# A change to a kernel

A Trainium2 kernel in Tile. Each change is traced through the code before it is run; then its result is given, and at the end why.

## The inputs

From the reference program:

~~~python
D_MODEL = 1024
BATCH = 1
SEQ = 512
DEPTH = 1
CHUNK = 64
Q_BLOCK = 128
N_MEM = 256
EPS = 1e-6
SSD_HEADS = 16
SSD_HEAD_DIM = 64
SSD_D_INNER = SSD_HEADS * SSD_HEAD_DIM
SSD_GROUPS = 4
SSD_STATE = 128
SSD_CONV = 4
SSD_XBC = SSD_D_INNER + 2 * SSD_GROUPS * SSD_STATE
MLA_HEADS = 16
MLA_Q_RANK = 384
MLA_KV_RANK = 256
MLA_NOPE = 64
MLA_ROPE = 32
MLA_V = 64
ROPE_THETA = 10000.0
MIX_WIDTH = SSD_D_INNER + MLA_HEADS * MLA_V
IN_SSD = SSD_D_INNER + SSD_XBC + SSD_HEADS
IN_MLA = MLA_Q_RANK + MLA_KV_RANK + MLA_ROPE
IN_WIDTH = IN_SSD + IN_MLA
MEM_HEADS = 4
MEM_HEAD_DIM = D_MODEL // MEM_HEADS
D_FF = 2816
FFN_CONV = 3
kernel_name = "hybrid_ssd_mla_memory_convffn_block"
~~~

The reference program's inputs, by name, type and shape:

~~~text
x: float32 [1, 512, 1024]
mem: float32 [1, 256, 1024]
positions: int32 [1, 512]
norm_mix_w: float32 [1, 1024]
w_in: float32 [1, 1024, 3760]
ssd_conv_w: float32 [1, 4, 2048]
ssd_conv_b: float32 [1, 2048]
ssd_dt_bias: float32 [1, 16]
ssd_a_log: float32 [1, 16]
ssd_d: float32 [1, 16]
ssd_norm_w: float32 [1, 1024]
mla_q_norm_w: float32 [1, 384]
mla_w_q_up: float32 [1, 384, 1536]
mla_kv_norm_w: float32 [1, 256]
mla_w_kv_up: float32 [1, 256, 2048]
w_out: float32 [1, 2048, 1024]
norm_memx_w: float32 [1, 1024]
norm_mem_w: float32 [1, 1024]
w_mem_q: float32 [1, 1024, 1024]
w_mem_k: float32 [1, 1024, 1024]
w_mem_v: float32 [1, 1024, 1024]
w_mem_o: float32 [1, 1024, 1024]
norm_ffn_w: float32 [1, 1024]
w_ffn_up: float32 [1, 1024, 5632]
ffn_conv_w: float32 [1, 3, 5632]
ffn_conv_b: float32 [1, 5632]
w_ffn_down: float32 [1, 2816, 1024]
norm_final_w: float32 [1024]
~~~

## The kernel

This version passes the check below. Parts that the changes do not touch are left out, as marked.

~~~python
import numpy as np
import concourse.bass as bass
import concourse.tile as tile
from concourse import mybir
from concourse._compat import with_exitstack
F32 = mybir.dt.float32
F32R = mybir.dt.float32r
I32 = mybir.dt.int32
AF = mybir.ActivationFunctionType
ALU = mybir.AluOpType
AX = mybir.AxisListType
P = 128
T = 512
NT = T // P
D = 1024
KD = D // P
EPS = 1e-6
SSD_H, SSD_G, SSD_N = 16, 4, 128
HPG = SSD_H // SSD_G
GW = 256
MLA_H, QR, KVR, NOPE, ROPE, VD = 16, 384, 256, 64, 32, 64
QH = NOPE + ROPE
KROWS = QH + NT
C_X, C_B, C_C, C_DT = 1024, 2048, 2560, 3072
LATW = SSD_H + QR + KVR + ROPE
MEM_H, MEM_D, NMEM = 4, 256, 256
FF = 2816
FM = FF // P
MASK_NEG = -float(2 ** 100)
PLAN = ('z z z z d a l l b', 'l l d a i q0 k0 p1 q1 b p1 q2 k1 p1 q3 k2', 'p1 d a k3 p1 b p1', 'p1 d U p2 b p3 s S')
def shape_constants():
    t = np.arange(P)[:, None]
    l = np.arange(P)[None, :]
    cen = ((t > 63) & (t <= l)).astype(np.float32) - ((t > l) & (t <= 63))
    c = np.concatenate([t == l, t <= l, cen, t <= l, t > l, np.ones((P, P))], axis=1).astype(np.float32)
    m = np.zeros((NT, 2, T), np.float32)
    for j in range(NT):
        m[j, 0, j * P:j * P + 64] = 1.0
        m[j, 1, j * P + 64:(j + 1) * P] = MASK_NEG
    f = np.array([np.float32(1.0) / np.float32(np.float64(10000.0) ** np.float64(np.float32(i) / np.float32(ROPE)))
                  for i in range(0, ROPE, 2)], np.float32).reshape(1, ROPE // 2)
    return c, m, f
def two_pi_parts():
    rest, parts = 2.0 * np.pi, []
    for _ in range(3):
        e = int(np.floor(np.log2(rest))) - 11
        p = np.floor(rest / 2.0 ** e) * 2.0 ** e
        parts.append(float(p))
        rest -= p
    return parts
@with_exitstack
def tile_block(ctx, tc, x, mem, positions, norm_mix_w, w_in, ssd_conv_w, ssd_conv_b, ssd_dt_bias,
               ssd_a_log, ssd_d, ssd_norm_w, mla_q_norm_w, mla_w_q_up, mla_kv_norm_w, mla_w_kv_up,
               w_out, norm_memx_w, norm_mem_w, w_mem_q, w_mem_k, w_mem_v, w_mem_o, norm_ffn_w,
               w_ffn_up, ffn_conv_w, ffn_conv_b, w_ffn_down, norm_final_w, consts, masks, inv_freq,
               out):
    nc = tc.nc
    PS = bass.MemoryType.PSUM
    base = ctx.enter_context(tc.tile_pool(name="base", bufs=1))
    psum = ctx.enter_context(tc.tile_pool(name="psum", bufs=1, space=PS))
    dram = ctx.enter_context(tc.tile_pool(name="dram", bufs=1, space=bass.MemoryType.DRAM))
    def bank(tag, bufs):
        return psum.tile([P, 512], F32, name=tag, tag=tag, bufs=bufs)
    def acc_bank():
        return bank("acc", 3)
    def tr_bank():
        return bank("tr", 2)
    def s_bank():
        return bank("s", 2)
    def pv_bank():
        return bank("pv", 1)
    def f32(ap):
        return ap.bitcast(F32)
    def split(hi, lo, src, scale=None):
        if scale is None:
            first = nc.scalar.copy(hi, src)
            nc.vector.tensor_tensor(lo, src, f32(hi), ALU.subtract)
            return first.ins
        else:
            nc.scalar.activation(hi, src, AF.Copy, scale=scale)
            nc.vector.scalar_tensor_tensor(lo, src, scale, f32(hi), ALU.mult, ALU.subtract)
    def mm3(acc, lhs, rhs, first, last, more=False):
        (lh, ll), (rh, rl) = lhs, rhs
        nc.tensor.matmul(acc, lhsT=lh, rhs=rh, start=first, stop=False, skip_group_check=more)
        nc.tensor.matmul(acc, lhsT=lh, rhs=rl, start=False, stop=False, skip_group_check=more)
        nc.tensor.matmul(acc, lhsT=ll, rhs=rh, start=False, stop=last, skip_group_check=more)
    def tsl(t):
        return slice(t * P, (t + 1) * P)
    cst = base.tile([P, 2 * P], F32, name="cst")
    ident, tril = cst[:, 0:P], cst[:, P:2 * P]
    act_tiles = [base.tile([P, KD, T], F32R, name=f"A{i}", tag=f"A{i}", bufs=1) for i in "hl"]
    neg_half = base.tile([P, 1], F32, name="neg_half")
    nc.vector.memset(neg_half, -0.5)
    def transpose(dst, src):
        n = src.shape[0]
        nc.tensor.transpose(dst, src, ident[:n, :n])
    def row_tile(r, src):
        n = r.shape[-1]
        nc.sync.dma_start(r, src.broadcast_to([P, n]))
        return r
    def k4(shape, name, dt=F32):
        return base.tile(list(shape), dt, name=name, tag="k4", bufs=13)
    def k1(shape, name, dt=F32):
        return base.tile(list(shape), dt, name=name, tag="k1", bufs=8)
    def kx(shape, name, dt=F32):
        return base.tile(list(shape), dt, name=name, tag="kx", bufs=1)
    def small(shape, name, bufs=4, dt=F32):
        return base.tile(shape, dt, name=name, tag=name, bufs=bufs)
    def rstd_of(ss, n, tag=""):
        ms = small([P, 1], "ms" + tag, 2 if tag else 4)
        nc.vector.tensor_scalar(ms, ss, 1.0 / n, EPS, ALU.mult, ALU.add)
        rs = small([P, 1], "rs" + tag, 2 if tag else 4)
        nc.gpsimd.tensor_tensor(rs, ms, neg_half, ALU.pow)
        return rs
    def wload(src, a, b):
        raw = base.tile([P, a, b], F32, name="wr", tag="wr", bufs=3)
        nc.sync.dma_start(raw, src)
        return raw
    def wsplit(raw, halves=False):
        _, a, b = raw.shape
        hi = base.tile([P, a, b], F32R, name="wh", tag="wh", bufs=4)
        lo = base.tile([P, a, b], F32R, name="wl", tag="wl", bufs=4)
        if halves:
            nc.scalar.copy(hi, raw)
            nc.vector.tensor_tensor(lo[:, 0:a // 2], raw[:, 0:a // 2], f32(hi[:, 0:a // 2]), ALU.subtract)
            nc.gpsimd.tensor_tensor(lo[:, a // 2:], raw[:, a // 2:], f32(hi[:, a // 2:]), ALU.subtract)
        else:
            split(hi, lo, raw)
        return hi, lo
    def wpage(src, a, b):
        return wsplit(wload(src, a, b))
    def wcols(w, c0, n, k0=0):
        v = w[k0:k0 + D, c0:c0 + n].rearrange("(k p) c -> p k c", p=P)
        if n == P:
            hi, lo = wpage(v, KD, n)
            return [(hi[:, 4 * j:4 * j + 4], lo[:, 4 * j:4 * j + 4]) for j in range(2)]
        kn = 1024 // n
        return [wpage(v[:, kn * j:kn * j + kn], kn, n) for j in range(KD // kn)]
    def fm_pass(acc, pages, m, act, n0, n1):
        for k in range(KD):
            hi, lo = pages[k // 4]
            mm3(acc[:, n0:n1], (hi[:, k % 4, tsl(m)], lo[:, k % 4, tsl(m)]),
                (act[0][:, k, n0:n1], act[1][:, k, n0:n1]), k == 0, k == KD - 1)
    def gemm_fm(pages, m, act, n, evac):
        acc = acc_bank()[:, :n]
        fm_pass(acc, pages, m, act, 0, n)
        evac(acc)
    def gemm_tm(pages, t, act, n, evac, new=acc_bank, between=None):
        ah, al = act
        acc = new()[:, :n]
        for k in range(KD):
            if between and k == KD // 2:
                between()
            kn = KD // len(pages)
            hi, lo = pages[k // kn]
            mm3(acc, (ah[:, k, tsl(t)], al[:, k, tsl(t)]), (hi[:, k % kn], lo[:, k % kn]), k == 0, k == KD - 1)
        evac(acc)
    def sq_part(src, ss, junk, scale=1.0):
        nc.scalar.activation(junk, src, AF.Square, scale=scale, accum_out=ss)
    def ss_total(parts):
        ss = small([P, 1], "ss")
        nc.vector.tensor_reduce(ss, parts, axis=AX.X, op=ALU.add)
        return ss
    def norm_T(xn, src, wrow, hi, lo, t, ss=None, bank=tr_bank):
        if ss is None:
            ss = small([P, 1], "ss")
            nc.scalar.activation(xn, src, AF.Square, accum_out=ss)
        rs = rstd_of(ss, D)
        for j in range(2):
            h = slice(512 * j, 512 * (j + 1))
            nc.vector.scalar_tensor_tensor(xn[:, h], src[:, h], rs, wrow[:, h], ALU.mult, ALU.mult)
            ps = bank().rearrange("p (k t) -> p k t", k=4)
            for k in range(4):
                transpose(ps[:, k], xn[:, tsl(4 * j + k)])
            split(hi[:, 4 * j:4 * j + 4, tsl(t)], lo[:, 4 * j:4 * j + 4, tsl(t)], ps)
    def act_pair(tag, shape=(P, KD, T)):
        return [base.tile(list(shape), F32R, name=f"{tag}{i}", tag=f"{tag}{i}", bufs=1) for i in "hl"]
    def page(name):
        return base.tile([P, 2, T], F32R, name=name, tag="L", bufs=5)
    hT = act_tiles
    fcw = base.tile([P, 3, 2 * FM], F32, name="fcw")
    fcb = base.tile([P, 2 * FM], F32, name="fcb")
    scw = base.tile([P, 4, 16], F32, name="scw")
    cosb = base.tile([P, NT, ROPE], F32, name="cosb")
    sinb = base.tile([P, NT, ROPE], F32, name="sinb")
    dt = base.tile([P, NT, SSD_H], F32, name="dt")
    dec = base.tile([P, 3, NT, SSD_H], F32, name="dec")
    cenT = base.tile([P, NT, SSD_H], F32, name="cenT")
    acT = dram.tile([NT, SSD_H, P], F32, name="acT")
    memT_d = dram.tile([P, 2, KD, NMEM], F32, name="memT_d")
    x1_d = dram.tile([NT, P, D], F32, name="x1_d")
# ... lines 192 to 194 left out
    def lat_units(c0, n):
        box = {}
        def unit(t, between=None):
            gemm_tm(box["p"], t, hT, n, lambda a: nc.scalar.copy(lat[:, t, c0:c0 + n], a), between=between)
        return [lambda t=t, **kw: unit(t, **kw) for t in range(NT)], box
    lat0, lat0_box = lat_units(0, 256)
    nw = k4([1, D], "nw")
    nc.sync.dma_start(nw, norm_mix_w)
    xt = [k4([P, D], "x") for t in range(NT)]
    for h in range(2):
        nc.sync.dma_start(xt[0][:, 512 * h:512 * (h + 1)], x[0, tsl(0), 512 * h:512 * (h + 1)])
    nc.sync.dma_start(ident, consts[:, 0:P])
    raws = [wload(w_in[0][512 * j:512 * (j + 1), C_DT:C_DT + 256].rearrange("(k p) c -> p k c", p=P), 4, 256)
            for j in range(2)]
    for t in range(1, NT):
        nc.sync.dma_start(xt[t], x[0, tsl(t), :])
    nc.sync.dma_start(tril, consts[:, P:2 * P])
    ones = k1([1, P], "ones")
    nc.vector.memset(ones, 1.0)
    scb = base.tile([P, 16], F32, name="scb")
    drow = base.tile([P, SSD_H], F32, name="drow")
    wrow = []
    E_ = mybir.EngineType
    with tc.manual_schedule(engines={E_.PE, E_.Activation, E_.DVE}):
        spin = acc_bank()
        def keep_warm(n):
            for _ in range(n):
                nc.tensor.matmul(spin[:, 0:P], lhsT=ones, rhs=ones, start=True, stop=True)
# ... lines 223 to 231 left out
        nc.vector.scalar_tensor_tensor(ms0, sa, EPS, sb, ALU.add, ALU.add)
        nc.gpsimd.tensor_tensor(rs0, ms0, neg_half, ALU.pow)
        rstd = {0: rs0}
        ps_ = {}
        def sq(t):
            ss = small([P, 1], "ss")
            nc.scalar.activation(xns[t], xt[t], AF.Square, accum_out=ss)
            rstd[t] = rstd_of(ss, D)
        def tr(t):
            for j in range(2):
                h = slice(512 * j, 512 * (j + 1))
                nc.vector.scalar_tensor_tensor(xns[t][:, h], xt[t][:, h], rstd[t], wrow[j], ALU.mult, ALU.mult)
                ps = ps_[t, j] = (pv_bank() if (2 * t + j) % 3 == 2 else tr_bank()).rearrange("p (k t) -> p k t", k=4)
                for k in range(4):
                    transpose(ps[:, k], xns[t][:, tsl(4 * j + k)])
        def ev(t):
            for j in range(2):
                last = split(hT[0][:, 4 * j:4 * j + 4, tsl(t)], hT[1][:, 4 * j:4 * j + 4, tsl(t)], ps_[t, j])
            return last
# ... lines 251 to 260 left out
        def turn_next(t):
            tr(t)
            if t + 1 < NT and t > 1:
                sq(t + 1)
            return ev(t)
# ... lines 266 to 270 left out
    dcst = k4([P, 4 * P], "dcst")
    nc.sync.dma_start(dcst, consts[:, 2 * P:])
    nc.sync.dma_start(drow, ssd_d.broadcast_to([P, SSD_H]))
    W = NT * SSD_H
    dtw = k4([P, 16, 64], "dtw")
# ... lines 276 to 278 left out
    nc.scalar.activation(ea, alog, AF.Exp)
    nc.vector.tensor_scalar(ea, ea, -1.0, None, ALU.mult)
    dt_n = iter(range(1, 16))
    def dt_tile(name):
        return dtw[:, next(dt_n)].rearrange("p (t h) -> p t h", t=NT)
# ... lines 284 to 288 left out
    den = dt_tile("den")
    nc.vector.tensor_scalar(den, e, 2.0, None, ALU.add)
    nc.vector.reciprocal(den, den)
    sv = dt_tile("sv")
# ... lines 293 to 295 left out
    ser = dt_tile("ser")
    nc.vector.tensor_scalar(ser, s2, 1.0 / 19, None, ALU.mult)
    for i in range(17, 2, -2):
        nc.vector.scalar_tensor_tensor(ser, ser, 1.0 / i, s2, ALU.add, ALU.mult)
# ... lines 300 to 309 left out
    nc.vector.tensor_copy(act_, ps[0:W, 0:P])
    nc.sync.dma_start(acT.rearrange("t h l -> (t h) l"), act_)
    ps = s_bank()
    nc.tensor.matmul(ps[:, 0:W], lhsT=cen, rhs=adt2, start=True, stop=True)
# ... lines 314 to 318 left out
    cw = k4([16, 5, P], "cw")
    nc.sync.dma_start(cw[:, 0:4], ssd_conv_w[0].rearrange("k (m p) -> m k p", p=P))
    nc.sync.dma_start(cw[:, 4], ssd_conv_b[0].rearrange("(m p) -> m p", p=P))
    ps = tr_bank()
    for k in range(5):
        transpose(ps[:, k * 16:(k + 1) * 16], cw[:, k])
    nc.vector.tensor_scalar(scw.rearrange("p k m -> p (k m)"), ps[:, 0:64], 0.5, None, ALU.mult)
    nc.vector.tensor_scalar(scb, ps[:, 64:80], 0.5, None, ALU.mult)
    fw = k4([2 * FM, 4, P], "fw")
    nc.sync.dma_start(fw[:, 0:3], ffn_conv_w[0].rearrange("k (m p) -> m k p", p=P))
    nc.sync.dma_start(fw[:, 3], ffn_conv_b[0].rearrange("(m p) -> m p", p=P))
    ps = tr_bank()
    psv = ps[:, 0:4 * 2 * FM].rearrange("p (k m) -> p k m", k=4)
    for k in range(4):
        transpose(psv[:, k], fw[:, k])
    nc.vector.tensor_scalar(fcw[:, :, 0:FM], psv[:, 0:3, 0:FM], 0.5, None, ALU.mult)
    nc.vector.tensor_copy(fcw[:, :, FM:], psv[:, 0:3, FM:])
    nc.vector.tensor_scalar(fcb[:, 0:FM], psv[:, 3, 0:FM], 0.5, None, ALU.mult)
    nc.vector.tensor_copy(fcb[:, FM:], psv[:, 3, FM:])
    rot = k4([P, 6, 64], "rot")
    pi_ = rot[:, 5, 0:NT].bitcast(I32)
    nc.sync.dma_start(pi_, positions[0].rearrange("(t p) -> p t", p=P))
    pf = rot[:, 0, 0:NT]
    nc.vector.tensor_copy(pf, pi_)
# ... lines 343 to 347 left out
    nc.vector.tensor_scalar(kk, ang, float(1.0 / (2 * np.pi)), magic, ALU.mult, ALU.add)
    nc.vector.tensor_scalar(kk, kk, magic, None, ALU.subtract)
    khi = rot[:, 4].rearrange("p (t f) -> p t f", t=NT).bitcast(F32R)
    split(khi, klo, kk)
# ... lines 352 to 356 left out
    nc.vector.scalar_tensor_tensor(kk, ang, -1.0, ang, ALU.mult, ALU.min)
    nc.vector.tensor_scalar(kk, kk, float(np.pi / 2), None, ALU.add)
    nc.scalar.activation(sinb[:, :, H2:], ang, AF.Sin)
    nc.scalar.activation(cosb[:, :, 0:H2], kk, AF.Sin)
    nc.vector.tensor_copy(cosb[:, :, H2:], cosb[:, :, 0:H2])
    nc.vector.tensor_scalar(sinb[:, :, 0:H2], sinb[:, :, H2:], -1.0, None, ALU.mult)
    mrow = row_tile(k4([P, D], "mrow"), norm_mem_w)
    mT = base.tile([P, 2, KD, NMEM], F32R, name="mT", tag="Bh", bufs=1)
    for s in range(2):
        mr = k4([P, D], "mr")
        nc.sync.dma_start(mr, mem[0, tsl(s), :])
        norm_T(k4([P, D], "xn"), mr, mrow, mT[:, 0], mT[:, 1], s)
    nc.sync.dma_start(memT_d, f32(mT))
    yS = act_pair("B")
    def conv_silu(acc, m, i):
        cb_ = cu[i]
        u, th = cb_[:, 0], cb_[:, 1]
        nc.scalar.activation(u, acc, AF.Identity, scale=scw[:, 3, m:m + 1], bias=scb[:, m:m + 1])
        for s in (1, 2, 3):
            nc.vector.scalar_tensor_tensor(u[:, s:], acc[:, :T - s], scw[:, 3 - s, m:m + 1], u[:, s:],
                                           ALU.mult, ALU.add)
        nc.scalar.activation(th, u, AF.Tanh)
        nc.vector.scalar_tensor_tensor(th, th, 1.0, u, ALU.add, ALU.mult)
        return th
    def to_rows(src):
        ps = tr_bank().rearrange("p (t f) -> p t f", t=NT)
        for t in range(NT):
            transpose(ps[:, t], src[:, tsl(t)])
        return ps
    grp = [dict() for _ in range(SSD_G)]
    BC = {"B": [], "C": []}
    cu, Br, xrow, Ms, xss = [], [], [], [], []
    def new(lst, shape, name, dt=F32):
        lst.append(k4(shape, name, dt))
# ... lines 391 to 397 left out
    zrow = base.tile([P, NT, GW], F32, name="zrow", tag="L", bufs=5)
# ... lines 399 to 416 left out
    def bc_unit(g, which):
        st = grp[g]
        def evac(acc):
            v = conv_silu(acc, (8 if which == "B" else 12) + g, which == "C")
            st[which] = BC[which][g % 2]
            split(st[which][:, 0], st[which][:, 1], v)
            st["v"] = v
        gemm_fm(wcols(w_in[0], (C_B if which == "B" else C_C) + P * g, P), 0, hT, T, evac)
    def bc_rows(g, which):
        st = grp[g]
        if which == "B":
            st["Br"] = Br[g % 2]
            split(st["Br"][:, 0], st["Br"][:, 1], to_rows(st["v"]))
    def x_unit(g, j):
        st = grp[g]
        if j == 0:
            st["x"] = xrow[g % 2]
            st["xp"] = wcols(w_in[0], C_X + GW * g, GW)
        def evac(acc):
            st["v"] = conv_silu(acc, 2 * g + j, j)
        gemm_fm(st["xp"], j, hT, T, evac)
    def x_rows(g, j):
        nc.scalar.copy(grp[g]["x"][:, :, tsl(j)], to_rows(grp[g]["v"]))
    def z_unit(g, t):
        st = grp[g]
        if t == 0:
            st["z"] = zrow
            st["zp"] = wcols(w_in[0], GW * g, GW)
            st["gw"] = row_tile(gw[g % 2], ssd_norm_w[:, g * GW:(g + 1) * GW])
        def evac(acc):
            zt = st["z"][:, t]
            nc.scalar.activation(zt, acc, AF.Tanh, scale=0.5)
            nc.vector.scalar_tensor_tensor(zt, zt, 1.0, acc, ALU.add, ALU.mult)
        gemm_tm(st["zp"], t, hT, GW, evac)
    def xbc_units(g):
        return [(lambda w=w: bc_unit(g, w), lambda w=w: bc_rows(g, w)) for w in "BC"] + \
               [(lambda j=j: x_unit(g, j), lambda j=j: x_rows(g, j)) for j in range(2)]
    def bch(a, n=64):
        return a.unsqueeze(2).broadcast_to([P, HPG, n])
    def h3(a):
        return a.rearrange("p (h d) -> p h d", h=HPG)
    def ssd_a(g, c):
        st, hs = grp[g], slice(g * HPG, (g + 1) * HPG)
        B, C = st["B"], st["C"]
        b = (g * NT + c) % 2
        E = aE[:, b]
        nc.gpsimd.dma_start(E, acT[c, hs, :].unsqueeze(0).broadcast_to([P, HPG, P]))
        cb = s_bank()[:, 0:P]
        mm3(cb, (B[:, 0, tsl(c)], B[:, 1, tsl(c)]), (C[:, 0, tsl(c)], C[:, 1, tsl(c)]), True, True)
# ... lines 466 to 472 left out
        M = Ms[b]
        split(M[:, 0], M[:, 1], E)
        xr = h3(st["x"][:, c])
        nc.gpsimd.tensor_tensor(xd[:, 0], xr, bch(dt[:, c, hs]), ALU.mult)
        nc.gpsimd.tensor_tensor(xd[:, 1], xd[:, 0], bch(dec[:, 1, c, hs]), ALU.mult)
        xs = xss[b]
        split(xs[:, 0], xs[:, 1], xd.rearrange("p i h d -> p i (h d)"))
        xD = xDs[b]
        nc.gpsimd.tensor_tensor(xD, xr, bch(drow[:, hs]), ALU.mult)
        st[c] = (M, xs, xD)
    def ssd_b(g, c):
# ... lines 484 to 486 left out
        if c:
            yo = s_bank()[:, 0:GW]
            S = st["S"][1]
            mm3(yo, (C[:, 0, tsl(c)], C[:, 1, tsl(c)]), S, True, True)
            nc.vector.tensor_tensor(y1, h3(yo), bch(dec[:, 0, c, hs]), ALU.mult)
            nc.gpsimd.tensor_tensor(xD, xD, y1, ALU.add)
        if c < NT - 1:
            sn = s_bank()[:, 0:GW]
# ... lines 495 to 498 left out
            else:
                raw = st["S"][0]
                nc.gpsimd.tensor_tensor(h3(raw), h3(raw), bch(dec[:, 2, c, hs]), ALU.mult)
                nc.vector.tensor_tensor(raw, sn, raw, ALU.add)
            split(Shl[0], Shl[1], raw)
# ... lines 504 to 516 left out
        nc.scalar.activation(y, y, AF.Copy, scale=rs)
        nc.gpsimd.tensor_tensor(y, y, st["gw"], ALU.mult)
        st["y", c] = y
    def ssd_d(g, c):
        y = grp[g].pop(("y", c))
        ps = tr_bank()[:, 0:GW].rearrange("p (k t) -> p k t", k=2)
        for k in range(2):
            transpose(ps[:, k], y[:, tsl(k)])
        split(yS[0][:, 2 * g:2 * g + 2, tsl(c)], yS[1][:, 2 * g:2 * g + 2, tsl(c)], ps)
    LT = []
    def lat_init():
        LT.extend(k4([P, 2, T], "lt", F32R) for _ in range(3))
        LT.extend(page("lt") for _ in range(2))
        qkl = k4([P, 1024], "qkl")
        box["qw"], box["kvw"] = row_tile(qkl[:, 0:QR], mla_q_norm_w), row_tile(qkl[:, QR:QR + KVR], mla_kv_norm_w)
        box["ln"] = qkl[:, QR + KVR:]
        nc.vector.tensor_scalar(box["qw"], box["qw"], float(QH) ** -0.5, None, ALU.mult)
        x4 = k4([P, 4, 256], "xo")
        xo.extend(x4[:, i] for i in range(3))
        box["lnk"] = [gw[0], x4[:, 3]]
    def lat_norm(t, o, n, w, l0, l1, ln):
        ss = small([P, 1], "ssl", 2)
        src = lat[:, t, SSD_H + o:SSD_H + o + n]
        nc.scalar.activation(ln, src, AF.Square, accum_out=ss)
        rs = rstd_of(ss, n, "l")
        nc.vector.scalar_tensor_tensor(ln, src, rs, w, ALU.mult, ALU.mult)
        ps = tr_bank().rearrange("p (k t) -> p k t", k=4)
        for k in range(l0, l1):
            transpose(ps[:, k - l0], ln[:, tsl(k - l0)])
        for k in range(l0, l1):
            split(LT[k][:, 0, tsl(t)], LT[k][:, 1, tsl(t)], ps[:, k - l0])
    def lat_q(t):
        lat_norm(t, 0, QR, box["qw"], 0, 3, box["ln"])
    def lat_kv(t):
        lat_norm(t, QR, KVR, box["kvw"], 3, 5, box["lnk"][t % 2])
        kr = lat[:, t, SSD_H + QR + KVR:]
        tmp = small([P, ROPE], "krt", 1)
        nc.vector.tensor_tensor(tmp[:, 0:H2], kr[:, H2:], sinb[:, t, 0:H2], ALU.mult)
        nc.vector.tensor_tensor(tmp[:, H2:], kr[:, 0:H2], sinb[:, t, H2:], ALU.mult)
        nc.vector.tensor_tensor(kr, kr, cosb[:, t], ALU.mult)
        nc.vector.tensor_tensor(kr, kr, tmp, ALU.add)
# ... lines 558 to 562 left out
    def out_part(half, i):
        j, t = divmod(i, NT)
        cc = slice(256 * j, 256 * (j + 1))
        if t == 0:
            v = w_out[0][512 * half:512 * (half + 1), cc].rearrange("(k p) c -> p k c", p=P)
            box["p"] = wpage(v, 4, 256)
        hi, lo = box["p"]
        xs_ = (xo1 if half else xo)[i % (4 if half else len(xo))]
        nc.sync.dma_start(xs_, x1_d[t, :, cc] if half else x[0, tsl(t), cc])
        acc = acc_bank()[:, 0:256]
        for k in range(4):
            kk = 4 * half + k
            mm3(acc, (yS[0][:, kk, tsl(t)], yS[1][:, kk, tsl(t)]), (hi[:, k], lo[:, k]), k == 0, k == 3)
        nc.vector.tensor_tensor(xs_, acc, xs_, ALU.add)
        nc.sync.dma_start(x1_d[t, :, cc], xs_)
    seq = [(g, c) for g in range(SSD_G) for c in range(NT)]
    late_pages = []
    def late_unit(t):
        n, c0 = LATW - 256, C_DT + 256
        if t == 0:
            late_pages.extend(wpage(w_in[0][2 * P * j:2 * P * (j + 1), c0:c0 + n].rearrange(
                "(k p) c -> p k c", p=P), 2, n) for j in range(4))
        acc = acc_bank()[:, :n]
        for k in range(KD):
            hi, lo = late_pages[k // 2]
            mm3(acc, (hT[0][:, k, tsl(t)], hT[1][:, k, tsl(t)]), (hi[:, k % 2], lo[:, k % 2]), k == 0, k == KD - 1)
        nc.scalar.copy(lat[:, t, 256:], acc)
# ... lines 590 to 592 left out
    rawM = base.tile([P, KD, T], F32, name="rawM", tag="Ah", bufs=1)
    slotM = base.tile([P, 2, 4, 2, 256], F32R, name="slotM", tag="Al", bufs=1)
    s1M = base.tile([P, 4, 256], F32, name="s1M")
    qrow = [k4([P, 2, 4, QH], "qrow") for _ in range(2)]
    kts, qts = [], []
    def setup_kq1():
        for b in range(2):
            kt = k4([P, 2, T], f"kt{b}", F32R)
            qt = k4([P, 2, T], f"qt{b}", F32R)
            for i, (tl, w) in enumerate(((qt, masks[:, 0]), (kt, masks[:, 1]))):
                nc.vector.memset(f32(tl[QH:KROWS, 1]), 0.0)
                nc.gpsimd.dma_start(tl[QH:KROWS, 0], w)
            kts.append(kt)
            qts.append(qt)
    def setup_kq2():
        ps = tr_bank()
        for t in range(NT):
            transpose(ps[0:QH, tsl(t)], lat[:, t, LATW - QH:])
        for kt in kts:
            split(kt[NOPE:QH, 0], kt[NOPE:QH, 1], ps[NOPE:QH])
    st = {}
    rts = [k1([P, 4, ROPE], "rt") for _ in range(2)]
    wkh, wkl = (page(n).rearrange("p i (n c) -> p i n c", n=2) for n in ("wkh", "wkl"))
    vs = [k4([P, 2, 2, 4, VD], "v", F32R) for _ in range(2)]
    pbs = [k4([P, 1024], "p") for _ in range(2)]
    p1s = [k1([P, 2 * P], "p1") for _ in range(2)]
    xo1 = [k1([P, 256], "xs_") for _ in range(4)]
    PT = kx([P, 2, 13, P], "PT", F32R)
    tM = [base.tile([P, 2, 512], F32, name="tM", tag=tag, bufs=bufs) for tag, bufs in (("kept8", 1), ("L", 5))]
    def q_up(q4):
        wq = mla_w_q_up[0][:, q4 * 4 * QH:(q4 + 1) * 4 * QH].rearrange("(k p) c -> p k c", p=P)
        pa = wpage(wq[:, 0:2], 2, 4 * QH)
        pb = wpage(wq[:, 2:3], 1, 4 * QH)
        st["q"] = []
        for t in range(NT):
            acc = acc_bank()[:, 0:4 * QH]
            for k in range(3):
                hi, lo = (pa[0][:, k], pa[1][:, k]) if k < 2 else (pb[0][:, 0], pb[1][:, 0])
                mm3(acc, (LT[k][:, 0, tsl(t)], LT[k][:, 1, tsl(t)]), (hi, lo), k == 0, k == 2)
            r = qrow[t // 2][:, t % 2]
            nc.scalar.copy(r.rearrange("p h c -> p (h c)"), acc)
            tm = rts[t % 2]
            bc = lambda a: a.unsqueeze(1).broadcast_to([P, 4, a.shape[1]])
            nc.gpsimd.tensor_tensor(tm[:, :, 0:H2], r[:, :, NOPE + H2:], bc(sinb[:, t, 0:H2]), ALU.mult)
            nc.gpsimd.tensor_tensor(tm[:, :, H2:], r[:, :, NOPE:NOPE + H2], bc(sinb[:, t, H2:]), ALU.mult)
            nc.gpsimd.tensor_tensor(r[:, :, NOPE:], r[:, :, NOPE:], bc(cosb[:, t]), ALU.mult)
            nc.gpsimd.tensor_tensor(r[:, :, NOPE:], r[:, :, NOPE:], tm, ALU.add)
            st["q"].append(r)
    def kv_page(q4):
        wkv = mla_w_kv_up[0][:, q4 * 512:(q4 + 1) * 512].rearrange("(k p) c -> p k c", p=P)
        raw = base.tile([P, 2, 512], F32, name="wr", tag="wr", bufs=3)
        nc.sync.dma_start(raw, wkv)
        for k in range(2):
            pv4 = lambda tl: tl[:, k].rearrange("p n (h d) -> p h n d", h=4)
            split(pv4(wkh), pv4(wkl), raw[:, k].rearrange("p (h n d) -> p h n d", h=4, n=2))
# ... lines 648 to 660 left out
    def k_pair(pr):
        kh, kl = wkh, wkl
        acc = acc_bank()
        for k in range(2):
            mm3(acc, (kh[:, k, 0, tsl(pr)], kl[:, k, 0, tsl(pr)]), (LT[3 + k][:, 0], LT[3 + k][:, 1]), k == 0, k == 1)
        for e in range(2):
            split(kts[e][0:NOPE, 0], kts[e][0:NOPE, 1], acc[e * NOPE:(e + 1) * NOPE])
    def prep(h):
        if h % 4 == 0:
            kv_page(h // 4)
        if h % 2 == 0:
            k_pair(h % 4 // 2)
        ps = acc_bank()
        for t in range(NT):
            transpose(ps[0:QH, tsl(t)], st["q"][t][:, h % 4])
        split(qts[h % 2][0:QH, 0], qts[h % 2][0:QH, 1], ps[0:QH])
    POFF = (384, None, 0, 512)
    def scores(h, qi):
# ... lines 679 to 697 left out
        nc.vector.reciprocal(ri, rsum)
        nc.gpsimd.tensor_scalar(p_, p_, ri, 1.0, ALU.mult, ALU.mult)
        st["p", h, qi] = p_
    def probs_T(h, qi):
        p_ = st.pop(("p", h, qi))
        ps = tr_bank()[:, 0:P * (qi + 1)].rearrange("p (k t) -> p k t", t=P)
        for k in range(qi + 1):
            transpose(ps[:, k], p_[:, tsl(k)])
        split(PT[:, 0, qi:4 * qi + 1:3], PT[:, 1, qi:4 * qi + 1:3], ps)
    def pv(h):
        h4, e = h % 4, h % 2
        acc = pv_bank()
        for kt in range(NT):
            lhs = st["v"][kt][:, h4 // 2, 2 * e:2 * e + 2].rearrange("p e d -> p (e d)")
            for i in range(2):
                nc.tensor.matmul(acc[:, kt * P:], lhsT=lhs, rhs=PT[:, i, 4 * kt:3 * kt + NT],
                                 start=(kt == 0 and i == 0), stop=(kt == NT - 1 and i == 1))
        y = rawM[:, h // 2]
        main, other = (slice(0, VD), slice(VD, P)) if e == 0 else (slice(VD, P), slice(0, VD))
        nc.scalar.copy(y[main], acc[other])
        nc.vector.tensor_tensor(y[main], acc[main], y[main], ALU.add)
        if h4 == 3:
            sums_M(h // 4)
    def quarterM(i, half, n=slice(0, 4)):
        return rawM.rearrange("p (n i) t -> p i n t", i=2)[:, i, n, 256 * half:256 * (half + 1)]
    def sums_M(n):
        split(slotM[:, 0, n], slotM[:, 1, n], rawM[:, 2 * n:2 * n + 2, 0:256])
        a11, a21, a12, a22 = (quarterM(i, half, n) for i in range(2) for half in range(2))
        nc.vector.tensor_tensor(s1M[:, n], a21, a22, ALU.subtract)
        nc.vector.tensor_tensor(a21, s1M[:, n], a11, ALU.subtract)
        nc.vector.tensor_tensor(a12, a12, a21, ALU.add)
    mem = {}
    def mem_k(m):
        if m == 0:
            mem["T"] = base.tile([P, 2, KD, NMEM], F32R, name="memT", tag="Bh", bufs=1)
            mem["K"] = base.tile([P, 2, KD, NMEM], F32R, name="memk", tag="Bl", bufs=1)
            for i in range(2):
                nc.gpsimd.dma_start(mem["T"][:, i], memT_d[:, i])
        if m % 2 == 0:
            mem["p"] = wcols(w_mem_k[0], P * m, 256)
        mk_, mT_ = mem["K"], mem["T"]
        gemm_fm(mem["p"], m % 2, (mT_[:, 0], mT_[:, 1]), NMEM, lambda a: split(mk_[:, 0, m], mk_[:, 1, m], a))
    def part(n):
        for _ in range(n):
            parts.pop(0)()
    def do(op, i):
        g, c = seq[i]
        if op == "z":
            z_unit(g, zn.pop(0))
        elif op == "l":
            late.pop(0)()
        elif op == "d":
            ssd_d(*seq[i - 1])
        elif op == "a":
            ssd_a(*seq[i + 1])
        elif op == "b":
            ssd_b(g, c)
        elif op == "i":
            lat_init()
        elif op[0] == "q":
            lat_q(int(op[1]))
        elif op[0] == "k":
            lat_kv(int(op[1]))
        elif op[0] == "p":
            part(int(op[1]))
        elif op == "s":
            setup_kq1()
        elif op == "U":
            q_up(0)
        elif op == "S":
            setup_kq2()
    zn = [0, 1, 2, 3]
    for i, (g, c) in enumerate(seq):
        if g + 1 < SSD_G:
            if c == 0:
                fills = xbc_units(g + 1)
            fills[c][0]()
            z_unit(g, c)
            fills[c][1]()
            if i:
                ssd_d(*seq[i - 1])
            ssd_a(*seq[i + 1])
            ssd_b(g, c)
        else:
            for op in PLAN[c].split():
                do(op, i)
    prep(0)
    ssd_d(*seq[-1])
    mv_ = []
    def mem_v(i):
        j, s = divmod(i, 2)
        mact = (mem["T"][:, 0], mem["T"][:, 1])
        if s == 0:
            mem["p"] = wcols(w_mem_v[0], 512 * j, 512)
            mv_.extend(page("memv").rearrange("p i (s d) -> p i s d", s=2) for _ in range(2))
        def evac(a):
            for e in range(2):
                mv = mv_[2 * j + e]
                split(mv[:, 0, s], mv[:, 1, s], a[:, 256 * e:256 * (e + 1)])
        gemm_tm(mem["p"], s, mact, 512, evac)
    v_units = [lambda i=i: mem_v(i) for i in range(4)]
    fills = parts + [lambda i=i: out_part(1, i) for i in range(16)] + [lambda m=m: mem_k(m) for m in range(8)]
    fills += v_units[:2]
    def fill_count(i, qi):
        return int(i < 0 or qi == 1 or (qi == 0 and i > 3))
    for i in range(-1, MLA_H):
        if i >= 0 and i % 4 == 0:
            v_up()
        for qi in range(NT):
            if i + 1 < MLA_H:
                scores(i + 1, qi)
            if qi == 3 and i + 2 < MLA_H:
                prep(i + 2)
            if i >= 0:
                probs_T(i, qi)
            for _ in range(fill_count(i, qi)):
                if fills:
                    fills.pop(0)()
        if i >= 0:
            pv(i)
        if i % 4 == 1 and i + 3 < MLA_H:
            q_up((i + 3) // 4)
    for u in fills:
        u()
    class Pages:
        def __init__(self, tiles, i):
            self.tiles, self.i = tiles, i
        def __getitem__(self, ix):
            p, k, n = ix
            return self.tiles[k][p, self.i, n]
    mk_, mT = mem["K"], mem["T"]
    mact = (mT[:, 0], mT[:, 1])
    xt = []
    for t in range(NT):
        xx = k4([P, D], "x")
        nc.sync.dma_start(xx, x1_d[t])
        xt.append(xx)
    def residual(w, k0, act):
        ssp = small([P, NT, 4], "ssp", 2)
        ah, al = act
        def evac(j, t, acc):
            xs_ = xt[t][:, 512 * j:512 * (j + 1)]
            nc.vector.tensor_tensor(xs_, acc, xs_, ALU.add)
            for i in range(2):
                sq_part(xs_[:, 256 * i:256 * (i + 1)], ssp[:, t, 2 * j + i:2 * j + i + 1], k1([P, 256], "sq"))
        first = [s_bank() if t == 3 else acc_bank() for t in range(NT)]
        for kp, (hi, lo) in enumerate(wcols(w, 0, 512, k0)):
            for t in range(NT):
                for i in range(2):
                    k = 2 * kp + i
                    mm3(first[t], (ah[:, k, tsl(t)], al[:, k, tsl(t)]), (hi[:, i], lo[:, i]), k == 0, k == KD - 1)
        for t in range(NT):
            evac(0, t, first[t])
        pages = wcols(w, 512, 512, k0)
        second = {}
        def unit(t, ks=range(KD)):
            if ks[0] == 0:
                second[t] = s_bank() if t == 0 else acc_bank()
            for k in ks:
                hi, lo = pages[k // 2]
                mm3(second[t], (ah[:, k, tsl(t)], al[:, k, tsl(t)]), (hi[:, k % 2], lo[:, k % 2]),
                    k == 0, k == KD - 1)
            if ks[-1] == KD - 1:
                evac(1, t, second[t])
        return ssp, unit
    wov = w_out[0][D:].rearrange("(k i p) c -> i p k c", i=2, p=P)
    ssp = small([P, NT, 4], "ssp", 2)
    c0, c1 = slice(0, 512), slice(512, D)
    def wquarter(g, i, n):
        return wov[i][:, 2 * g:2 * g + 2, 512 * n:512 * (n + 1)]
    def more(dst, src):
        nc.gpsimd.dma_start(dst, src, accum_op=ALU.add)
    def slots_M(s):
        return slotM[:, 0, :, s], slotM[:, 1, :, s]
    def product_M(banks, slot, raws, first=True, then=None):
        for g in range(2):
            hi, lo = wsplit(raws[g])
            for t in range(2):
                for k in range(2):
                    mm3(banks[t], (slot[0][:, 2 * g + k, tsl(t)], slot[1][:, 2 * g + k, tsl(t)]), (hi[:, k], lo[:, k]),
                        first and g == k == 0, g == k == 1, not first)
            if then:
                then(g)
    def add_M(banks, t0, c, op=ALU.add, final=False):
        for t in range(2):
            xs_ = xt[t0 + t][:, c]
            if op == ALU.add:
                nc.vector.tensor_tensor(xs_, banks[t], xs_, ALU.add)
            else:
                nc.vector.tensor_tensor(xs_, xs_, banks[t], ALU.subtract)
            if final:
                squares_M(t0 + t, c)
    def squares_M(t, c):
        for i in range(2):
            j = c.start // 256 + i
            sq_part(xt[t][:, 256 * j:256 * (j + 1)], ssp[:, t, j:j + 1], k1([P, 256], "sq"))
    for g in range(2):
        nc.sync.dma_start(tM[g], wquarter(g, 0, 0))
    b21 = [wload(wquarter(g, 1, 0), 2, 512) for g in range(2)]
    ub = [acc_bank() for _ in range(2)]
    product_M(ub, slots_M(0), tM, then=lambda g: more(tM[g], wquarter(g, 0, 1)))
    add_M(ub, 0, c0)
    rb = [s_bank() for _ in range(2)]
    product_M(rb, slots_M(1), b21)
    add_M(rb, 0, c0, final=True)
    split(*slots_M(0), s1M)
    t3 = [wload(wquarter(g, 1, 1), 2, 512) for g in range(2)]
    for g in range(2):
        more(t3[g], wquarter(g, 0, 1))
    vb = [tr_bank() for _ in range(2)]
    product_M(vb, slots_M(0), tM, then=lambda g: more(tM[g], wquarter(g, 1, 1)))
    add_M(vb, 2, c1)
    nc.vector.scalar_tensor_tensor(s1M, quarterM(0, 1), -1.0, quarterM(1, 1), ALU.mult, ALU.subtract)
    split(*slots_M(1), s1M)
    zb = [acc_bank(), pv_bank()]
    product_M(zb, slots_M(1), t3)
    add_M(zb, 2, c1, ALU.subtract)
    split(*slots_M(0), quarterM(0, 1))
    b22 = [wload(wquarter(g, 1, 1), 2, 512) for g in range(2)]
    product_M(ub, slots_M(0), tM, first=False, then=lambda g: more(tM[g], wquarter(g, 1, 0)))
    add_M(ub, 2, c1, ALU.subtract, final=True)
    add_M(ub, 0, c1, ALU.subtract)
    add_M(ub, 2, c0)
    split(*slots_M(1), quarterM(1, 0))
    product_M(vb, slots_M(1), b22, first=False)
    add_M(vb, 0, c1, final=True)
    s22 = [k4([P, 4, 256], "s22", F32R) for _ in range(2)]
    split(*s22, quarterM(1, 1))
    pages = [wsplit(tM[g]) for g in range(2)]
    def last_M(t):
        for k in range(4):
            hi, lo = pages[k // 2]
            mm3(zb[t], (s22[0][:, k, tsl(t)], s22[1][:, k, tsl(t)]), (hi[:, k % 2], lo[:, k % 2]), False, k == 3, True)
        xs_ = xt[2 + t][:, c0]
        nc.vector.tensor_tensor(xs_, zb[t], xs_, ALU.add)
        squares_M(2 + t, c0)
    wrow = row_tile(k4([P, D], "wrow"), norm_memx_w)
    h2 = act_pair("A")
    xn2 = kx([P, 3, D], "xn2")
    left = v_units[2:]
    last_M(0)
    for step in (0, None, 1, -1, 2, 3, -1):
        if step is None:
            last_M(1)
        elif step < 0:
            left.pop(0)()
        else:
            norm_T(xn2[:, step % 3], xt[step], wrow, h2[0], h2[1], step, ss_total(ssp[:, step]),
                   s_bank if step % 2 else tr_bank)
    qbuf = base.tile([P, 2, 2, 2, T], F32R, name="mq", tag="Bh", bufs=1)
    oM = [k4([P, 2, T], "oM", F32R) for _ in range(KD)]
    qs = {}
    def mq(hd, m):
        if m == 0:
            qs["p"] = wcols(w_mem_q[0], MEM_D * hd, MEM_D)
        q = qbuf[:, hd % 2, m]
        gemm_fm(qs["p"], m, h2, T, lambda a: split(q[:, 0], q[:, 1], a, float(MEM_D) ** -0.5))
        qs[hd, m] = q
    def msc(hd, t):
        s = s_bank()[:, 0:NMEM]
# ... lines 958 to 966 left out
        nc.vector.reciprocal(ri, rsum)
        nc.gpsimd.tensor_scalar(p_, p_, ri, 1.0, ALU.mult, ALU.mult)
        qs["s", hd, t] = p_
    def mpt(hd, t):
        ps = tr_bank()[:, 0:NMEM].rearrange("p (k t) -> p k t", t=P)
        for k in range(2):
            transpose(ps[:, k], qs["s", hd, t][:, tsl(k)])
        split(PT[:, 0, :, tsl(t)], PT[:, 1, :, tsl(t)], ps)
    probs = [k4([P, NT, NMEM], "mp"), base.tile([P, NT, NMEM], F32, name="mp", tag="L", bufs=5)]
    PT = kx([P, 2, 2, T], "mPT", F32R)
# ... lines 977 to 1003 left out
        def sums(t):
            rs3[t] = rstd_of(ss_total(ssp[:, t]), D)
        def scaled(t):
            for j in range(2):
                h = slice(512 * j, 512 * (j + 1))
                nc.vector.scalar_tensor_tensor(xn3[:, t % 3, h], xt[t][:, h], rs3[t], wrow[:, h], ALU.mult, ALU.mult)
        def turn(t):
            for j in range(2):
                ps = ps3[t, j] = (s_bank() if t % 2 else tr_bank()).rearrange("p (k t) -> p k t", k=4)
                for k in range(4):
                    transpose(ps[:, k], xn3[:, t % 3, tsl(4 * j + k)])
        def store(t):
            for j in range(2):
                split(h3t[0][:, 4 * j:4 * j + 4, tsl(t)], h3t[1][:, 4 * j:4 * j + 4, tsl(t)], ps3[t, j])
# ... lines 1018 to 1047 left out
    NG = (FM // 2 + 1) // 2
    HT = T // 2
    gsz = [min(2, FM // 2 - 2 * g) for g in range(NG)]
    rawu = []
    for tag in ("Bh", "Bl"):
        tl = base.tile([P, 4, 2, T], F32, name="rawB", tag=tag, bufs=1)
# ... lines 1054 to 1060 left out
    def raw_of(g, i):
        return rawu[2 * g + i] if g < NG - 1 else rawu[2 * g][:, i:i + 1]
    def quarter(g, i, half):
        return raw_of(g, i)[:, :, HT * half:HT * (half + 1)]
    def slot(g, s):
        n = gsz[g]
        u = slotu[2 * g + s].rearrange("p i (n t) -> p i n t", n=2) if n == 2 else \
            slotu[2 * g].rearrange("p i (n t) -> p i n t", n=2)[:, s].unsqueeze(2)
        return u[:, 0], u[:, 1]
    sums = {}
    spare = [base.tile([P, 2, HT], F32, name="spare")]
    def prepare(g):
        a11, a21, a12, a22 = (quarter(g, i, h) for i in range(2) for h in range(2))
        split(*slot(g, 1), a12)
        split(*slot(g, 0), a11)
        s1 = spare.pop()[:, 0:gsz[g]]
        nc.vector.tensor_tensor(s1, a21, a22, ALU.subtract)
        nc.vector.tensor_tensor(a21, s1, a11, ALU.subtract)
        nc.vector.tensor_tensor(a12, a12, a21, ALU.add)
        sums[g] = {"s1": s1, "s2": a21, "s4": a12, "a22": a22}
        spare.append(a11)
    cbuf = kx([P, 6, T], "cbuf")
    rot_ = {}
    def ctile(name):
        i = rot_[name] = 1 - rot_.get(name, 1)
        return cbuf[:, ("ug", "uv", "th").index(name) * 2 + i]
    def conv(acc, m, name):
        u = ctile(name)
        nc.scalar.activation(u, acc, AF.Identity, scale=fcw[:, 2, m:m + 1], bias=fcb[:, m:m + 1])
        for s in (1, 2):
            nc.vector.scalar_tensor_tensor(u[:, s:], acc[:, :T - s], fcw[:, 2 - s, m:m + 1], u[:, s:],
                                           ALU.mult, ALU.add)
        return u
    def gate(g):
        th = ctile("th")
        nc.scalar.activation(th, g, AF.Tanh)
        nc.vector.scalar_tensor_tensor(th, th, 1.0, g, ALU.add, ALU.mult)
        return th
# ... lines 1099 to 1109 left out
            def evac(a):
                th = ths[m]
                nc.vector.tensor_tensor(raw_of(j // 2, m)[:, j % 2], th, conv(a, FM + mi, "uv"), ALU.mult)
# ... lines 1113 to 1121 left out
    def wq(g, i, n):
        return wdv[i][:, 2 * g:2 * g + gsz[g], 512 * n:512 * (n + 1)]
    def fetch(dst, g, i, n):
        nc.sync.dma_start(dst, wq(g, i, n))
        return dst
    def more(dst, g, i, n):
        nc.gpsimd.dma_start(dst, wq(g, i, n), accum_op=ALU.add)
    kept = []
    for tag in ("Ah", "Al"):
        tl = base.tile([P, 4, 2, 512], F32, name="kept", tag=tag, bufs=1)
        kept += [tl[:, i] for i in range(4)]
    kept.append(base.tile([P, 2, 512], F32, name="kept8", tag="kept8", bufs=1))
    b21 = [wload(wq(g, 1, 0), gsz[g], 512) for g in range(3)]
    tw = []
    for g in range(NG):
        tw.append(fetch(kept[g][:, 0:gsz[g]], g, 0, 0))
        if g >= 3:
            b21.append(wload(wq(g, 1, 0), gsz[g], 512))
    def product(banks, s, raws, first=True, then=None):
        for g in range(NG):
            hi, lo = wsplit(raws[g])
            ah, al = slot(g, s)
            for t in range(2):
                for k in range(gsz[g]):
                    mm3(banks[t], (ah[:, k, tsl(t)], al[:, k, tsl(t)]), (hi[:, k], lo[:, k]),
                        first and g == k == 0, g == NG - 1 and k == gsz[g] - 1, not first)
            if then:
                then(g)
    def add(banks, t0, c, op=ALU.add):
        for t in range(2):
            xs_ = xt[t0 + t][:, c]
            if op == ALU.add:
                nc.vector.tensor_tensor(xs_, banks[t], xs_, ALU.add)
            else:
                nc.vector.tensor_tensor(xs_, xs_, banks[t], ALU.subtract)
    def square(t, c, i):
        sq_part(xt[t][:, c], ssf[:, t, i:i + 1], fin[:, 2, 0:c.stop - c.start], float(D) ** -0.5)
    def ready(t0, c):
        for t in (t0, t0 + 1):
            square(t, c, 1)
            nc.vector.tensor_tensor(xt[t][:, c], xt[t][:, c], frow[:, c], ALU.mult)
    def finish(t, n, early, late):
        rs = small([P, 1], "rs")
        nc.gpsimd.tensor_tensor(rs, ss_total(ssf[:, t, 0:n]), neg_half, ALU.pow)
        a, b = xt[t][:, early], xt[t][:, late]
        nc.vector.scalar_tensor_tensor(b, b, rs, frow[:, late], ALU.mult, ALU.mult)
        nc.sync.dma_start(out[0, tsl(t), late], b)
        nc.scalar.activation(a, a, AF.Copy, scale=rs)
        nc.scalar.dma_start(out[0, tsl(t), early], a)
# ... lines 1171 to 1173 left out
    ub = [tr_bank() for _ in range(2)]
    yw = [kept[NG + i][:, 0:gsz[i]] for i in range(3)] + [None] * 3
    def after_p1(g):
        more(tw[g], g, 0, 1)
        split(*slot(g, 1), sums[g]["s1"])
        if g < 3:
            fetch(yw[g], g, 1, 1)
# ... lines 1181 to 1184 left out
    def after_p5(g):
        more(tw[g], g, 1, 1)
        split(*slot(g, 0), sums[g]["s2"])
        if g >= 3:
            yw[g] = wload(wq(g, 1, 1), gsz[g], 512)
    product(vb, 1, tw, then=after_p5)
    add(vb, 2, c1)
    def after_p6(g):
        more(tw[g], g, 1, 0)
        split(*slot(g, 1), sums[g]["s4"])
    product(ub, 0, tw, first=False, then=after_p6)
    add(ub, 0, c1, ALU.subtract)
    def after_p3(g):
        more(yw[g], g, 0, 1)
        s3 = sums[g]["s2"]
        nc.vector.scalar_tensor_tensor(s3, s3, -1.0, sums[g]["a22"], ALU.mult, ALU.subtract)
        split(*slot(g, 0), s3)
# ... lines 1202 to 1212 left out
    def last(g, page, which):
        hi, lo = page
        ah, al = slot(g, 1)
        for t, acc, c in which:
            for k in range(gsz[g]):
                mm3(acc, (ah[:, k, tsl(t)], al[:, k, tsl(t)]), (hi[:, k, c], lo[:, k, c]),
                    g == k == 0, g == NG - 1 and k == gsz[g] - 1)
    held = []
# ... lines 1221 to 1229 left out
        t, acc, c = part_
# ... lines 1231 to 1235 left out
_INS = ['x', 'mem', 'positions', 'norm_mix_w', 'w_in', 'ssd_conv_w', 'ssd_conv_b', 'ssd_dt_bias',
        'ssd_a_log', 'ssd_d', 'ssd_norm_w', 'mla_q_norm_w', 'mla_w_q_up', 'mla_kv_norm_w',
        'mla_w_kv_up', 'w_out', 'norm_memx_w', 'norm_mem_w', 'w_mem_q', 'w_mem_k', 'w_mem_v',
        'w_mem_o', 'norm_ffn_w', 'w_ffn_up', 'ffn_conv_w', 'ffn_conv_b', 'w_ffn_down', 'norm_final_w']
def kernel(**inputs):
# ... lines 1241 to 1247 left out
    for name, a in named:
        arrays[f"in_{name}_dram"] = a
        args.append(nc.dram_tensor(f"in_{name}_dram", a.shape, mybir.dt.from_np(a.dtype), kind="ExternalInput").ap())
    args.append(nc.dram_tensor("out_0_dram", (1, T, D), F32, kind="ExternalOutput").ap())
# ... lines 1252 to 1256 left out
~~~

## The check

Each version is built for the chip and then run in the instruction-level simulator with its race detector on. The run must end, and the outputs must be finite and agree with the reference within bounds. A version can fail by a data race, a semaphore race, a deadlock, NaN or inf, wrong values, a read of memory that it has not written, or a refusal by the build. The simulator fills memory that was never written with NaN and refuses most reads of bytes that still belong to an earlier tile. Tile gives a tile its slot at its first write; tiles of one tag take their slots in the order in which the code first writes them, while other ready work may be reordered; a deadlock over slots is found when the kernel is built. The race detector takes semaphore waits and drains, with what follows from them, as order. Queue order serves between TensorE's matmuls and transposes, except in the row-tile case below; on another engine it does not order a compute instruction's write after an earlier compute instruction's read, whatever the distance. It also counts as data races, when nothing orders them, two engines on one PSUM bank and 32-partition quadrant, reads included; two matmuls from different row tiles of one tiling mode into one bank and quadrant; and two Pool instructions in which different Q7 cores both read or both write the same 16 partitions, the cores being counted from each operand's start partition. A wait on an engine's compute instruction covers its earlier compute instructions. Most reads of SBUF or PSUM bytes last written under another tensor's name are refused, padding included.

## Change 1, to the kernel above

~~~diff
--- before.py
+++ after.py
@@ -619,6 +619,9 @@
     xo1 = [k1([P, 256], "xs_") for _ in range(4)]
     PT = kx([P, 2, 13, P], "PT", F32R)
     tM = [base.tile([P, 2, 512], F32, name="tM", tag=tag, bufs=bufs) for tag, bufs in (("kept8", 1), ("L", 5))]
+    wov = w_out[0][D:].rearrange("(k i p) c -> i p k c", i=2, p=P)
+    def wquarter(g, i, n):
+        return wov[i][:, 2 * g:2 * g + 2, 512 * n:512 * (n + 1)]
     def q_up(q4):
         wq = mla_w_q_up[0][:, q4 * 4 * QH:(q4 + 1) * 4 * QH].rearrange("(k p) c -> p k c", p=P)
         pa = wpage(wq[:, 0:2], 2, 4 * QH)
@@ -716,12 +719,14 @@
         main, other = (slice(0, VD), slice(VD, P)) if e == 0 else (slice(VD, P), slice(0, VD))
         nc.scalar.copy(y[main], acc[other])
         nc.vector.tensor_tensor(y[main], acc[main], y[main], ALU.add)
+        if e == 1:
+            s = h4 // 2
+            split(slotM[:, 0, h // 4, s], slotM[:, 1, h // 4, s], y[:, 0:256])
         if h4 == 3:
             sums_M(h // 4)
     def quarterM(i, half, n=slice(0, 4)):
         return rawM.rearrange("p (n i) t -> p i n t", i=2)[:, i, n, 256 * half:256 * (half + 1)]
     def sums_M(n):
-        split(slotM[:, 0, n], slotM[:, 1, n], rawM[:, 2 * n:2 * n + 2, 0:256])
         a11, a21, a12, a22 = (quarterM(i, half, n) for i in range(2) for half in range(2))
         nc.vector.tensor_tensor(s1M[:, n], a21, a22, ALU.subtract)
         nc.vector.tensor_tensor(a21, s1M[:, n], a11, ALU.subtract)
@@ -732,7 +737,7 @@
             mem["T"] = base.tile([P, 2, KD, NMEM], F32R, name="memT", tag="Bh", bufs=1)
             mem["K"] = base.tile([P, 2, KD, NMEM], F32R, name="memk", tag="Bl", bufs=1)
             for i in range(2):
-                nc.gpsimd.dma_start(mem["T"][:, i], memT_d[:, i])
+                nc.sync.dma_start(f32(mem["T"][:, i]), memT_d[:, i])
         if m % 2 == 0:
             mem["p"] = wcols(w_mem_k[0], P * m, 256)
         mk_, mT_ = mem["K"], mem["T"]
@@ -783,6 +788,8 @@
                 do(op, i)
     prep(0)
     ssd_d(*seq[-1])
+    for g in range(2):
+        nc.sync.dma_start(tM[g], wquarter(g, 0, 0))
     mv_ = []
     def mem_v(i):
         j, s = divmod(i, 2)
@@ -797,7 +804,6 @@
         gemm_tm(mem["p"], s, mact, 512, evac)
     v_units = [lambda i=i: mem_v(i) for i in range(4)]
     fills = parts + [lambda i=i: out_part(1, i) for i in range(16)] + [lambda m=m: mem_k(m) for m in range(8)]
-    fills += v_units[:2]
     def fill_count(i, qi):
         return int(i < 0 or qi == 1 or (qi == 0 and i > 3))
     for i in range(-1, MLA_H):
@@ -860,11 +866,8 @@
             if ks[-1] == KD - 1:
                 evac(1, t, second[t])
         return ssp, unit
-    wov = w_out[0][D:].rearrange("(k i p) c -> i p k c", i=2, p=P)
     ssp = small([P, NT, 4], "ssp", 2)
     c0, c1 = slice(0, 512), slice(512, D)
-    def wquarter(g, i, n):
-        return wov[i][:, 2 * g:2 * g + 2, 512 * n:512 * (n + 1)]
     def more(dst, src):
         nc.gpsimd.dma_start(dst, src, accum_op=ALU.add)
     def slots_M(s):
@@ -891,8 +894,6 @@
         for i in range(2):
             j = c.start // 256 + i
             sq_part(xt[t][:, 256 * j:256 * (j + 1)], ssp[:, t, j:j + 1], k1([P, 256], "sq"))
-    for g in range(2):
-        nc.sync.dma_start(tM[g], wquarter(g, 0, 0))
     b21 = [wload(wquarter(g, 1, 0), 2, 512) for g in range(2)]
     ub = [acc_bank() for _ in range(2)]
     product_M(ub, slots_M(0), tM, then=lambda g: more(tM[g], wquarter(g, 0, 1)))
@@ -934,9 +935,9 @@
     wrow = row_tile(k4([P, D], "wrow"), norm_memx_w)
     h2 = act_pair("A")
     xn2 = kx([P, 3, D], "xn2")
-    left = v_units[2:]
+    left = v_units[:]
     last_M(0)
-    for step in (0, None, 1, -1, 2, 3, -1):
+    for step in (0, None, 1, -1, -1, 2, 3, -1, -1):
         if step is None:
             last_M(1)
         elif step < 0:
~~~

### Trace

1. The diff in order.
   - `wov` and `wquarter` move up beside the `tM` declaration; their later copies go.
   - `pv` gains a `split` of `y[:, 0:256]` into `slotM` (tag Al) at odd `h`, and `sums_M` loses its two-page `split`.
   - `mem_k` loads `memT_d` on `nc.sync` through `f32(...)` instead of on `nc.gpsimd` (tag Bh).
   - The first `tM` loads (tags kept8 and L) move to just after `ssd_d(*seq[-1])`.
   - `v_units[:2]` leave `fills`. `left` now has four units, and the step tuple four `-1` entries.

2. Names first. `wov = w_out[0][D:]` covers 1024 rows; with i=2 and p=128, k is 4. `wquarter(g, 0, 0)` is [128, 2, 512], equal to `tM[g]`. `wquarter` is defined before its new first call and stays visible to the later `b21`, `t3` and `b22` loads. This closes.

3. Does the finer `split` write the same elements? For h=1: h//2=0, h//4=0, s=0. For h=7: h//2=3, n=1, s=1; the old slice `rawM[:, 2:4, 0:256]` put page 3 at index 1. For h=15: page 7, n=3, s=1. All match.
   - Is `y` complete then? Even h writes rows 0:64 and odd h rows 64:128, each by `nc.scalar.copy` and a vector add, before the `if e == 1` block.
   - Could `sums_M` overwrite the source first? The unpacking gives `a12` = page 1, half 0. `nc.vector.tensor_tensor(a12, a12, a21, ALU.add)` runs at h4 == 3, after the page's `split` has been traced. The tracked write-after-read holds it back.

4. Operands of that `split`: ScalarE copies SBUF to SBUF, and VectorE subtracts two SBUF inputs that start at partition 0. The Trainium skill's vector-engine page warns of two SBUF inputs from different quadrants; here both share one. `slotM` is first written at h=1 rather than h=3. The previous Al tenant in the printed lines is `hT[1]`, whose printed readers (the projections and `late_unit`) are all traced before attention. No cycle arises there.

5. Slots of tag L, bufs=5. First writes before the move: `zrow`, two `lt` in `lat_kv`, then `wkh` and `wkl` in `kv_page(0)` inside `prep(0)`. The new `tM[1]` load follows `prep(0)`, so it is sixth and takes a released slot. Is `zrow` releasable? Group 3 has its z units and `ssd_b` traced by the end of the sequence loop, before this DMA. Next come the four `memv` pages, traced after attention; `lt`, `lt`, `wkh` and `wkl` can free their four slots by then. `mp`, the next one, can use the slot of `tM[1]`, last read by `wsplit(tM[g])`. `v_up` is partly left out, but its call precedes the end of attention. No printed dependency closes a ring.

6. Tag kept8: `tM[0]` is written earlier, and its later tenant `kept8` comes in the final stage. An unprinted earlier tenant cannot be excluded. The printed readers of `tM[0]` start in `product_M(ub, ...)`, and the accumulating `more` is traced after that product's `wsplit`; Tile makes it wait.

7. Do the deferred units run with live data? Tuple: 0, None, 1, v0, v1, 2, 3, v2, v3. v0 sets `mem["p"]` for j=0 and v1 uses it; v2 and v3 do the same for j=1. All `mem_k` calls are finished, so `mem["p"]` is not overwritten in between. `qbuf`, the next Bh tenant, is first written in `mq`, after v3's last read of `mem["T"]`.

8. Page slots in that region: `pages` holds two of four `wh` and two of four `wl` slots until `last_M(1)`. That call precedes v0, which needs four of each. v2's four follow v1's reads. The acc tag has three banks; `zb[0]` is freed after `last_M(0)`, and each unit takes one bank and evacuates it with `split`. This closes.

9. The DMA change. Does the uncast copy leave unrounded float32r operands? `norm_T` wrote `mT` through `split` into F32R tiles, and `nc.sync.dma_start(memT_d, f32(mT))` stored those rounded bytes. The new copy moves F32 to F32, so the same bytes return. The skill's DMA page ties casts to GpSimd; with both sides F32 there is no cast, and SP is legal. Could the build insist on an F32R-typed producer? `nc.vector.memset(f32(tl[QH:KROWS, 1]), 0.0)` already feeds an F32R tile through an F32 view, but that is a memset and not a DMA. The Trainium skill does not say, so this stays the residual doubt. The load stays on `mem["T"]`'s own tile, after yS's `out_part(1, ...)` reads in `fills`, so the Bh order holds.

10. Weighing: indices, slots and lifetimes close. The riskiest new access is the `tM[1]` load into tag L, closed by its place after `prep(0)` and the last `ssd_b`. The F32 view as a matmul operand's producer is the remaining risk, a build refusal. The forecast is a pass.

Verdict before the run: it passes the check (chance of passing: 70 in 100).

### Result

The version passed the check. It also gave the right result on a Trainium2 chip.

## Why change 1 passed

A near version deadlocked:

~~~text
DeadlockException: Deadlock detected!
Tile kept8_8916 (needed by I-9090, InstDMACopy from kernel.py::1127) is waiting for a slot of tag 'kept8' (without tag= or offset=, a tile's tag is its name) of pool 'base' (bufs=1); all of that tag's slots are held by tM_705.
Tile bc_492 (needed by I-878, InstTensorCopy from kernel.py::76) is waiting for a slot of tag 'L' of pool 'base' (bufs=5); all of that tag's slots are held by bc_470, bc_473, bc_475, tM_706, zrow_476.
Tile memT_4839 (needed by I-4841, InstDMACopy from kernel.py::742) is waiting for a slot of tag 'Bh' of pool 'base' (bufs=1); all of that tag's slots are held by Bh_467.
[cut]
~~~

From that version to this one:

~~~diff
--- before.py
+++ after.py
@@ -623,6 +623,4 @@
     def wquarter(g, i, n):
         return wov[i][:, 2 * g:2 * g + 2, 512 * n:512 * (n + 1)]
-    for g in range(2):
-        nc.sync.dma_start(tM[g], wquarter(g, 0, 0))
     def q_up(q4):
         wq = mla_w_q_up[0][:, q4 * 4 * QH:(q4 + 1) * 4 * QH].rearrange("(k p) c -> p k c", p=P)
@@ -791,4 +789,6 @@
     prep(0)
     ssd_d(*seq[-1])
+    for g in range(2):
+        nc.sync.dma_start(tM[g], wquarter(g, 0, 0))
     mv_ = []
     def mem_v(i):
@@ -805,5 +805,4 @@
     v_units = [lambda i=i: mem_v(i) for i in range(4)]
     fills = parts + [lambda i=i: out_part(1, i) for i in range(16)] + [lambda m=m: mem_k(m) for m in range(8)]
-    fills += v_units[:1]
     def fill_count(i, qi):
         return int(i < 0 or qi == 1 or (qi == 0 and i > 3))
@@ -937,7 +936,7 @@
     h2 = act_pair("A")
     xn2 = kx([P, 3, D], "xn2")
-    left = v_units[1:]
+    left = v_units[:]
     last_M(0)
-    for step in (0, None, 1, -1, -1, 2, 3, -1):
+    for step in (0, None, 1, -1, -1, 2, 3, -1, -1):
         if step is None:
             last_M(1)
~~~

The place where this change could most easily have broken is the early load of `tM[1]`, a tile of tag L (`bufs=5`). Its last reader, `wsplit(tM[g])`, is traced after attention, so from its first write it keeps one slot for all of that time. What keeps it right is `nc.sync.dma_start(tM[g], wquarter(g, 0, 0))` standing after `prep(0)` and `ssd_d(*seq[-1])`. Every L tile that the sequence loop writes is then first written ahead of it.

The near version had this loop directly after `wquarter`, before the sequence loop. Its message lists the L slots as held by `bc_470`, `bc_473`, `bc_475`, `zrow_476` and `tM_706`, with `bc_492` waiting. The `tM` tile had taken one of the five slots, and its release depends on work behind `bc_492`. The waits on Bh (held by `Bh_467`) and kept8 (held by `tM_705`) likely follow from this; the message is cut. The rule: tiles of one tag are first written in code order, and a slot is held until its tile's reads and writes are done. The near version also put one `mem_v` unit in `fills`; no run shows that edit alone (not run).

The trace in hindsight. The forecast was right, and step 5 decided it: the `tM[1]` load stands after the loop. One claim there is false: "First writes before the move: `zrow`, two `lt` in `lat_kv`, then `wkh` and `wkl`", with the load "sixth". The message shows four `bc` tiles also in tag L: `bc_470`, `bc_473`, `bc_475` and `bc_492`. With those, nine named tiles come ahead, so the load is at least tenth. Their declaration is among left-out lines. The step's conclusion survives, since `bc` tiles, written in the loop, precede the load. The result settles the doubt in step 9 about the F32 view and the doubt in step 6 about an earlier kept8 tenant. Step 5 rested partly on `v_up` and called it "partly left out"; in fact only its call is printed, and its whole definition is left out.

To carry over. When a load into a rotating Tile tag is hoisted, list every tile of that tag first written between the new place and the tile's last reader, and check that they fit in the remaining slots without that reader having run.
